# A change to a kernel

A Trainium2 kernel in raw Bass. Each change is traced through the code before it is run; then its result is given, and at the end why.

## The inputs

From the reference program:

~~~python
D_MODEL = 1024
BATCH = 1
SEQ = 512
DEPTH = 1
GRID_W = 64
CTX_LEN = 256
EPS = 1e-6
NA_HEADS = 8
HEAD_DIM = 64
NA_WIDTH = NA_HEADS * HEAD_DIM
NA_ROWS = 8
NA_COLS = 16
ROPE_THETA = 10000.0
SSD_HEADS = 8
SSD_HEAD_DIM = 64
SSD_WIDTH = SSD_HEADS * SSD_HEAD_DIM
SSD_GROUPS = 2
SSD_STATE = 128
SSD_CONV = 3
SSD_CHUNK = 128
GN = SSD_GROUPS * SSD_STATE
XBC_WIDTH = SSD_WIDTH + 2 * GN
MIX_WIDTH = NA_WIDTH + SSD_WIDTH
IN_WIDTH = 3 * NA_WIDTH + SSD_WIDTH + XBC_WIDTH + 2 * SSD_HEADS
D_FF = 2816
FFN_CONV = 3
N_MIXERS = 2
ATT_Q_HEADS = 16
ATT_KV_HEADS = 4
ATT_GROUP = ATT_Q_HEADS // ATT_KV_HEADS
ATT_HEAD_DIM = 64
WINDOW = 128
ATT_BLOCK = 128
REL_BUCKETS = 32
REL_MAX_DIST = 128
RET_HEADS = 4
RET_QK_DIM = D_MODEL // RET_HEADS
RET_V_DIM = 2 * RET_QK_DIM
RET_CHUNK = 128
ROPE_BASE = 10000.0
FFN_HIDDEN = -(-8 * D_MODEL // (3 * 256)) * 256
_drawn_inputs = setup_inputs
def setup_inputs(seed=0):
    out = dict(first_inputs(seed))
    for name, value in second_inputs(seed + 1).items():
        if name != "x":
            out[name + "_2"] = value
    return out
def setup_inputs(seed=0):
    import zlib
    import numpy as np
    out = dict(_drawn_inputs(seed))
    spreads = {}
    factors = {'ctx': 17.372,
     'rpb': 7.085,
     'ssd_conv_b': 8.0,
     'ssd_d': 8.0,
     'ffn_conv_b': 8.0,
     'att_sink_2': 8.0,
     'mix_norm_pre_2': 4.493,
     'mix_norm_post_2': 3.291,
     'ffn_norm_pre_2': 3.019,
     'ffn_norm_post_2': 4.415,
     'c_ctx': 5.075}
    for name, (base, spread) in spreads.items():
        noise = np.random.default_rng([zlib.crc32(name.encode()), seed]).standard_normal(out[name].shape)
        drawn = base * np.exp(spread * noise) if base else spread * noise
        out[name] = __import__('jax').numpy.asarray(drawn.astype(out[name].dtype))
    for name, factor in factors.items():
        out[name] = (out[name] * factor).astype(out[name].dtype)
    return out
~~~

## The kernel

This version passes the check below. Parts that the changes do not touch are left out, as marked.

~~~python
from contextlib import ExitStack
import concourse.bass as bass
import numpy as np
from concourse import mybir
ALU = mybir.AluOpType
ACT = mybir.ActivationFunctionType
F32 = mybir.dt.float32
F32R = mybir.dt.float32r
AX_X = mybir.AxisListType.X
P = 128
D = 1024
DC = D // P
S = 512
CTX = 256
ROWS = 8
EPS = 1e-6
# ... lines 17 to 19 left out
FF = 2816
FC = FF // P
# ... lines 22 to 24 left out
BLK = 2048
B_IN, B_OUT, B_UP, B_DOWN = 0, 12, 16, 38
B_QKV, B_O, B_UP2, B_DOWN2, B_END = 49, 55, 59, 81, 92
# ... lines 28 to 37 left out
for _n, _w in [("norm1", 8), ("norm2", 8), ("final", 8), ("mixpre", 8), ("mixpost", 8), ("ffnpre", 8),
               ("ffnpost", 8), ("ssdnorm", 4), ("conv", 32), ("d", 4), ("fconv", 4 * FC), ("adab", 48),
               ("adab2", 48), ("cvec", 16), ("c2", 8), ("sink", 16), ("dtb", 1), ("alog", 1), ("relb", 16)]:
    PCOL[_n] = (_at, _w)
# ... lines 42 to 48 stand in the diff
ARENA = 28672
A_HCTX, A_ACC1, A_VT, A_VCT, A_XSCT, A_BCT = 0, 2048, 6144, 8192, 9216, 10240
A_KT, A_KCT, A_X, A_XST, A_BT, A_CT, A_COS, A_SIN, A_TMP = 10752, 12800, 13824, 17920, 19968, 20992, 22016, 22528, 23040
A_QT, A_ZT, A_CON2 = 13824, 25088, 15872
# ... lines 53 to 59 stand in the diff
        self.eng, self.sem, self.n, self.turn = eng, sem, 0, 0
    def __call__(self, ins):
        self.n += 1
        ins.then_inc(self.sem, 1)
        self.eng.wait_ge(self.sem, self.n + self.turn)
    def loop(self, i, per):
        self.turn, self.per, self.at = i * per, per, self.n
# ... lines 67 to 69 left out
def build(nc, T):
    es = ExitStack()
    with es:
        def sb(name, shape, dt=F32):
            return es.enter_context(nc.sbuf_tensor(name, shape, dt))
        def sem(name):
            return es.enter_context(nc.semaphore(name))
        ps = [es.enter_context(nc.psum_tensor(f"bank{i}", [P, 512], F32)) for i in range(8)]
# ... lines 78 to 80 left out
        h_hi = sb("h_hi", [P, DC, S], F32R)
        h_lo = sb("h_lo", [P, DC, S], F32R)
        ada = sb("ada_ring", [P, 2 * BLK])
# ... lines 84 to 87 left out
        small = sb("small", [P, 1024])
# ... lines 89 to 99 left out
        def A(at, *dims):
            return view(arena, at, *dims)
        def par_(name, rows=P):
            return par[0:rows, PCOL[name][0]:PCOL[name][0] + PCOL[name][1]]
        def con_(name):
            return con[:, CCOL[name][0]:CCOL[name][0] + CCOL[name][1]]
        ident, trif, trib, ones = con_("ident"), con_("trif"), con_("trib"), con_("ones")
# ... lines 107 to 111 left out
        mod2 = view(small, 104, 48)
        silu_c2, gain3, gain4 = view(small, 152, DC), view(small, 160, DC), view(small, 168, DC)
        post1, post2 = view(small, 176, DC), view(small, 184, DC)
# ... lines 115 to 126 left out
        hi_done, lo_done = sem("hi_done"), sem("lo_done")
        half_used = sem("half_used")
# ... lines 129 to 131 left out
        silu_done, ada_used = sem("silu_done"), sem("ada_used")
        row_done, row_out, modt_done, mod_ready = sem("row_done"), sem("row_out"), sem("modt_done"), sem("mod_ready")
        dve_ch = sem("dve_chain")
        sq_done, sq_used, mean_done = sem("sq_done"), sem("sq_used"), sem("mean_done")
        xn_done, aff_done, h_low, hctx_ready = sem("xn_done"), sem("aff_done"), sem("h_low"), sem("hctx_ready")
        tap_done, tap_silu = sem("tap_done"), sem("tap_silu")
        dt_done, dt_act, dt_dve = sem("dt_done"), sem("dt_act"), sem("dt_dve")
        tr_done, tr_even, tr_odd = sem("tr_done"), sem("tr_even"), sem("tr_odd")
# ... lines 140 to 146 stand in the diff
        yn_done, xr_odd, out_odd = sem("yn_done"), sem("xr_odd"), sem("out_odd")
        at1 = {n: sem(f"att1_{n}") for n in ("zero", "scores", "top", "nmax", "probs", "rinv", "norm", "ptr", "pt", "pv", "ohi", "olo")}
        at2 = {n: sem(f"att2_{n}") for n in ("zero", "scores", "nmax", "probs", "sinkin", "sinke", "rinv", "norm",
                                              "ptr", "pt_act", "pt_dve", "pv", "ohi", "olo")}
        sd = {n: sem(f"ssd_{n}") for n in ("tr", "tok", "cs", "col", "wend", "xw", "st", "stf", "cb", "cbf", "bc",
                                           "dmin", "dexp", "e", "bcf", "m", "y", "yf", "yz", "sq", "mean", "root", "yn", "hi", "lo")}
        brow_dram = nc.dram_tensor("bias_rows", (16, 512), F32, kind="Internal").ap()
        copies_dram = nc.dram_tensor("bias_copies", (16, P, 512), F32, kind="Internal").ap()
# ... lines 155 to 161 stand in the diff
                                      A(A_CT, 2, S), A(A_ZT, 4, S))
        vkey, vctx, xtok, btok = A(A_VKEY, 8, 512), A(A_VCTX, 2, 512), A(A_XTOK, 6, 512), A(A_BTOK, 6, 256)
# ... lines 164 to 169 left out
        def load_ada(eng, src, c, off=0):
# ... lines 171 to 173 left out
        def load_block(sp, b, off=0, wait_pe=False):
# ... lines 175 to 180 left out
        def high(act, b, off=0):
            act.wait_ge(raw_in[b % 2], 16 * (b // 2 + 1) + off * 8)
            if b >= 2:
                act.wait_ge(half_used, 2 * (b - 1) + 2 * off)
            nc.scalar.activation(w_hi[b % 2][:], w_raw[b % 2][:], ACT.Copy).then_inc(hi_done, 1)
        def low(pool, b, off=0):
            pool.wait_ge(hi_done, b + 1 + off)
            if b >= 2:
                pool.wait_ge(half_used, 2 * (b - 1) + 2 * off)
            for q in range(4):
# ... lines 191 to 200 stand in the diff
                pe.wait_ge(lo_done, b + 1 + off)
# ... lines 202 to 210 stand in the diff
                pe.wait_ge(h_low, h_from + k + 1)
                for ft in (0, 1):
# ... lines 213 to 255 stand in the diff
            if k:
                dve.wait_ge(sq_used, k)
            if c == 0 and r >= 2:
                dve.wait_ge(mean_done, r)
            s = buf[:, 2, 0:n] if r != 1 else tmp[:, 3, 0:n]
            if c == 0:
                nc.vector.tensor_copy(s, buf[:, k % 2, 0:n]).then_inc(sq_used, 1)
            else:
                nc.vector.tensor_tensor(s, s, buf[:, k % 2, 0:n], ALU.add).then_inc(sq_used, 1)
        def mean(pe, r, buf, bank, n=S):
            pe.wait_ge(sq_used, 8 * r + 8)
            s = buf[:, 2, 0:n] if r != 1 else tmp[:, 3, 0:n]
# ... lines 268 to 286 stand in the diff
                src = xn[:, c % 2, :] if m else X[:, c, :]
                nc.scalar.activation(h_hi[:, c, :], src, ACT.Identity, bias=shift(c), scale=gain(c))
                if k >= 2:
# ... lines 290 to 296 stand in the diff
                    if k >= 2:
                        dve.wait_ge(aff_done, k - 1)
                    nc.vector.tensor_tensor(xn[:, c % 2, :], src[:, c, :], ps[bank][:, :], ALU.mult).then_inc(xn_done, 1)
                if c >= 1:
# ... lines 301 to 306 stand in the diff
        wdt_hi, wdt_lo = sb("w_dt_hi", [P, DC * 16], F32R), sb("w_dt_lo", [P, DC * 16], F32R)
        wdt_ready, hctx_scaled, xr_done, v2_done, v2_free, mod2_ready, wdt_h, vwin_ready = map(sem, (
            "wdt_ready", "hctx_scaled", "xr_done", "v2_done", "v2_free", "mod2_ready", "wdt_h", "vwin_ready"))
        F_OUT, F_UP, F_QKV, F_O, F_UP2 = 20, 28, 72, 84, 92
# ... lines 311 to 685 left out
                    last = nc.tensor.matmul(ps[7][:, c:c + 1], y_sq[:, f, :], con_("mean512")[:, 0:1], start=f == 0, stop=f == 3)
# ... lines 687 to 802 left out
        def _(sp):
# ... lines 804 to 838 left out
            sp.dma_start(XR, T["x"].rearrange("p (c n) -> p c n", c=DC)).then_inc(x_again, 16)
            with sp.Fori(0, 11) as i:
                for u in range(2):
                    load_block(sp, B_UP + u, 2 * i)
# ... lines 843 to 854 stand in the diff
            with sp.Fori(0, 3) as i:
# ... lines 856 to 868 left out
        def _(pool):
            def lows(b0, blocks):
                with pool.Fori(0, blocks // 2) as i:
                    low(pool, b0, 2 * i)
                    low(pool, b0 + 1, 2 * i)
# ... lines 874 to 877 left out
            nc.gpsimd.memset(A(A_QT, 4096), 0.0).then_inc(at1["zero"], 1)
# ... lines 879 to 893 stand in the diff
            lows(B_O + 2, 4)
# ... lines 895 to 903 left out
        def _(pe):
# ... lines 905 to 991 left out
            def tiles(b0, f0, turns):
                with pe.Fori(0, turns) as i:
                    for n in range(4):
                        pe.wait_ge(tile_free, f0 + n - 3 + 4 * i)
                        products(pe, b0 + n // 2, n % 2, ps[n], 2 * i)
# ... lines 997 to 1010 left out
            def lead_half(k0, k1):
                for k in range(k0, k1):
                    for n in range(4):
# ... lines 1014 to 1029 stand in the diff
                pe.wait_ge(sd["lo"], k - 3)
                for ft in (0, 1):
# ... lines 1032 to 1065 stand in the diff
                for f in range(2):
                    at = (t % 2) * 256 + f * 128
                    last = nc.tensor.transpose(ps[4 + t // 2][:, at:at + 128], vt2[:, f, t * 128:(t + 1) * 128], ident)
            last.then_inc(v2_done, 1)
            pe.wait_ge(v2_free, 4)
            pe.wait_ge(tile_free, F_O)
# ... lines 1072 to 1078 stand in the diff
                for t in range(4):
                    last = nc.tensor.matmul(ps[5][:, t:t + 1], SQ2[:, f % 2, t * P:(t + 1) * P], con_("mean")[:, 0:1],
# ... lines 1081 to 1084 left out
            spread(pe, 5, 5).then_inc(scale_out, 1)
            pe.wait_ge(tile_free, F_UP2)
            lead(pe, B_UP2, 24)
# ... lines 1088 to 1095 stand in the diff
            act.wait_ge(par_in, 16)
            nc.scalar.activation(silu_c, par_("cvec").rearrange("p (a b) -> p a b", b=2), ACT.Silu).then_inc(silu_done, 1)
            nc.scalar.activation(silu_c2, par_("c2"), ACT.Silu).then_inc(silu_done, 1)
            act.wait_ge(x_in, 16)
            for c in range(DC):
# ... lines 1101 to 1106 stand in the diff
                last = nc.scalar.activation(A(A_ACC1, 2048)[0:2, j * 512:(j + 1) * 512], ps[j][0:2, :], ACT.Copy)
# ... lines 1108 to 1118 left out
            for c in range(DC):
                nc.scalar.activation(HC[:, c, :], HC[:, c, :], ACT.Identity, bias=mod1[:, c, 1:2],
                                     scale=gain1[:, c, 1:2]).then_inc(hctx_ready, 1)
# ... lines 1122 to 1164 left out
            def gate(b0, f0, conv_taps, u, i=0):
                act.wait_ge(tile_free, f0 + 2 * u - 2 + 4 * i)
                act.wait_ge(half_used, 2 * b0 + 2 * u + 1 + 4 * i)
                buf, bank = HB2[:, u % 2, :], ps[2 * (u % 2)]
                if conv_taps:
                    j = 2 * i + u
                    nc.scalar.activation(buf, bank[:, :], ACT.Identity, bias=fconv[:, 3, bass.ds(j, 1)],
                                         scale=fconv[:, 1, bass.ds(j, 1)]).then_inc(tap_done, 1)
# ... lines 1173 to 1177 left out
            def glu(b0, f0, conv_taps, n):
# ... lines 1179 to 1181 left out
                gate(b0, f0, conv_taps, 20)
                for t in range(2):
# ... lines 1184 to 1201 stand in the diff
                if n % 2:
                    high(act, B_OUT + n // 2 + 2)
# ... lines 1204 to 1228 stand in the diff
                if n % 2:
                    high(act, B_O + n // 2 + 2)
            root(act, 4, 4)
            for f in range(DC):
# ... lines 1233 to 1236 left out
                squares(act, 5, f, XR[:, f, :], SQ2)
# ... lines 1238 to 1247 stand in the diff
            link = Chain(dve, dve_ch)
            def add_ada1(c):
                k, s = c % 8, c % 2
                dst = acc1[:, (c // 8 - 1) * BLK:(c // 8) * BLK]
# ... lines 1252 to 1254 left out
                if k == 0:
                    nc.vector.tensor_scalar(dst, src, by, None, ALU.mult).then_inc(ada_used, 1)
                else:
                    nc.vector.scalar_tensor_tensor(out=dst, in0=src, scalar=by, in1=dst, op0=ALU.mult, op1=ALU.add).then_inc(ada_used, 1)
# ... lines 1259 to 1276 stand in the diff
                nc.vector.scalar_tensor_tensor(out=buf[:, 0:n - 1], in0=src[:, 1:n], scalar=w[:, 2, m], in1=buf[:, 0:n - 1],
                                               op0=ALU.mult, op1=ALU.add).then_inc(done, 1)
# ... lines 1279 to 1408 left out
            for n in range(8):
# ... lines 1410 to 1475 stand in the diff
                                               op0=ALU.mult, op1=ALU.mult).then_inc(xr_done, 1)
            for n in range(12):
                dve.wait_ge(half_used, 2 * B_QKV + n + 1)
                bank = ps[n % 4]
                if n < 2:
                    dve.wait_ge(at2["zero"], 1)
                    for k in range(4):
                        to, of = slice(64 * (k % 2), 64 * (k % 2) + 64), slice(64 * (k // 2), 64 * (k // 2) + 64)
# ... lines 1484 to 1490 left out
            for t in range(4):
                src = ps[4 + t // 2][:, 256 * (t % 2):256 * (t % 2) + 256].rearrange("p (g n) -> p g n", g=4)
                nc.vector.tensor_copy(vtok2[:, t].rearrange("p g (b n) -> p g b n", b=2),
                                      src.unsqueeze(2).to_broadcast([P, 4, 2, 64])).then_inc(v2_free, 1)
            attention2_dve(dve, link)
# ... lines 1496 to 1502 stand in the diff
                                                   op0=ALU.mult, op1=ALU.mult).then_inc(yn_done, 1)
# ... lines 1504 to 1517 left out
            with dve.Fori(0, 10) as i:
# ... lines 1519 to 1534 stand in the diff
def t5_bucket(rel):
# ... lines 1536 to 1542 left out
def constants():
    i = np.arange(P)
    f32 = np.float32
# ... lines 1546 to 1552 stand in the diff
        start = np.clip(qc - NA_COLS // 2, 0, 64 - NA_COLS)
# ... lines 1554 to 1567 left out
def kernel(**inputs):
# ... lines 1569 to 1573 left out
    def tiles(w, order=None):
        t = w.reshape(DC, P, -1, P)
        if order is not None:
            t = t[:, :, order]
# ... lines 1578 to 1584 stand in the diff
    w = np.concatenate([
        tiles(w_in[:, :DT_COL], order), tiles(a["w_out"][0]), tiles(a["ffn_w_up"][0], pairs), down(a["ffn_w_down"][0]),
        tiles(a["att_w_qkv_2"][0], [8, 9, 10, 11] + list(range(8))), tiles(a["att_w_o_2"][0]),
# ... lines 1588 to 1594 stand in the diff
    p = {
# ... lines 1596 to 1629 left out
~~~

## The check

Each version is built for the chip and then run in the instruction-level simulator with its race detector on. The run must end, and the outputs must be finite and agree with the reference within bounds. A version can fail by a data race, a semaphore race, a deadlock, NaN or inf, wrong values, a read of memory that it has not written, or a refusal by the build. The simulator fills memory that was never written with NaN and refuses most reads of bytes that still belong to an earlier tile. The race detector takes semaphore waits and drains, with what follows from them, as order. Queue order serves between TensorE's matmuls and transposes, except in the row-tile case below; on another engine it does not order a compute instruction's write after an earlier compute instruction's read, whatever the distance. It also counts as data races, when nothing orders them, two engines on one PSUM bank and 32-partition quadrant, reads included; two matmuls from different row tiles of one tiling mode into one bank and quadrant; and two Pool instructions in which different Q7 cores both read or both write the same 16 partitions, the cores being counted from each operand's start partition. A wait on an engine's compute instruction covers its earlier compute instructions. Most reads of SBUF or PSUM bytes last written under another tensor's name are refused, padding included.

## Change 1, to the kernel above

~~~diff
--- before.py
+++ after.py
@@ -42,7 +42,7 @@
     _at += _w
 NPAR = _at
 CCOL, _at = {}, 0
-for _n, _w in [("ident", 128), ("trif", 128), ("trib", 128), ("ones", 128), ("mean", 128), ("mean512", 128), ("eps", 1)]:
+for _n, _w in [("ident", 128), ("trif", 128), ("trib", 128), ("ones", 128), ("mean", 128), ("mean512", 128), ("eps", 1), ("epseps", 1)]:
     CCOL[_n] = (_at, _w)
     _at += _w
 NCON = _at
@@ -53,7 +53,7 @@
 A_VCTX, A_VKEY, A_DTROW, A_XTOK, A_BTOK = 0, 2048, 22016, 6144, 22016
 A_VWIN, A_PROB, A_PT = 1024, [9216, 9728, 10240, 1024], [23552, 27136]
 A_HIN, A_XW, A_STATE, A_XDT, A_CS, A_CB, A_E = 2048, 0, 1024, 0, 10240, 14336, 22016
-A_XR, A_HID, A_ACC2, A_T, A_SQ = 0, 4096, 15360, 21504, 23552
+A_XR, A_HID, A_ROW2, A_T, A_SQ = 0, 4096, 15360, 21504, 23552
 A2_Q, A2_K, A2_BIAS, A2_PROB, A2_PT, A2_Y = 4096, 8192, 12288, 18432, 21504, 4096
 class Chain:
     def __init__(self, eng, sem):
@@ -140,7 +140,7 @@
         col_done, modb_ready = sem("col_done"), sem("modb_ready")
         brow_done, brow_sb, brow_out, copies_out = sem("brow_done"), sem("brow_sb"), sem("brow_out"), sem("copies_out")
         bias_in, bias2_in = sem("bias_in"), sem("bias2_in")
-        down_done, down_free = sem("down_done"), sem("down_free")
+        down_free = sem("down_free")
         low_chunks_read = sem("low_chunks_read")
         g_hi, g_split = sem("g_hi"), sem("g_split")
         out_ready, out_done = sem("out_ready"), sem("out_done")
@@ -155,7 +155,7 @@
         block = es.enter_context(nc.Block())
         row_slot = [ada[:, 0:BLK], ada[:, BLK:], A(A_ACC1, BLK), A(A_ACC1 + BLK, BLK)]
         X, XR, HC = A(A_X, DC, S), A(A_XR, DC, S), A(A_HCTX, DC, CTX)
-        acc1, acc2 = A(A_ACC1, 4096), A(A_ACC2, 6144)
+        acc1, row2 = A(A_ACC1, 4096), A(A_ROW2, 1024)
         HID, YN = A(A_HID, FC, S), A(A2_Y, DC, S)
         q1, kT, kcT, vT, vcT = view4(arena, A_QT, 4, 2, S), A(A_KT, 4, S), A(A_KCT, 4, CTX), A(A_VT, 4, S), A(A_VCT, 4, CTX)
         xsT, xscT, bT, bcT, cT, zT = (A(A_XST, 4, S), A(A_XSCT, 4, CTX), A(A_BT, 2, S), A(A_BCT, 2, CTX),
@@ -191,10 +191,10 @@
                 part = slice(q * 512, q * 512 + 512)
                 last = nc.gpsimd.tensor_tensor(w_lo[b % 2][:, part], w_raw[b % 2][:, part], w_hi[b % 2][:, part], ALU.subtract)
             last.then_inc(lo_done, 1)
-        def chunk_products(b, ft, bank, k):
+        def chunk_products(b, ft, bank, k, first=0, final=DC - 1):
             hi, lo = (w[b % 2][:, :].rearrange("p (f k n) -> p f k n", f=2, k=DC) for w in (w_hi, w_lo))
             for m, (w, x) in enumerate(((hi, h_hi), (hi, h_lo), (lo, h_hi))):
-                last = nc.tensor.matmul(bank[:, :], w[:, ft, k, :], x[:, k, :], start=k == 0 and m == 0, stop=k == DC - 1 and m == 2)
+                last = nc.tensor.matmul(bank[:, :], w[:, ft, k, :], x[:, k, :], start=k == first and m == 0, stop=k == final and m == 2)
             return last
         def products(pe, b, ft, bank, off=0):
             if ft == 0:
@@ -202,9 +202,19 @@
             for k in range(DC):
                 last = chunk_products(b, ft, bank, k)
             last.then_inc(half_used, 1)
-        def lead(pe, b, h_from, ctx_product=None):
+        def lead(pe, b, h_from, ctx_product=None, between=None):
             pe.wait_ge(lo_done, b + 1)
-            for k in range(DC):
+            for k in range(4):
+                pe.wait_ge(h_low, h_from + k + 1)
+                for ft in (0, 1):
+                    chunk_products(b, ft, ps[ft], k)
+            if between:
+                between()
+            pe.wait_ge(lo_done, b + 2)
+            for k in range(4):
+                for ft in (0, 1):
+                    chunk_products(b + 1, ft, ps[2 + ft], k)
+            for k in range(4, DC):
                 if k == DC - 1 and ctx_product:
                     ctx_product(0)
                     ctx_product(1)
@@ -213,43 +223,32 @@
                     last = chunk_products(b, ft, ps[ft], k)
                     if k == DC - 1:
                         last.then_inc(half_used, 1)
-            pe.wait_ge(lo_done, b + 2)
             for ft in (0, 1):
                 if ctx_product:
                     ctx_product(2 + ft)
-                for k in range(DC):
+                for k in range(4, DC):
                     last = chunk_products(b + 1, ft, ps[2 + ft], k)
                 last.then_inc(half_used, 1)
-        def down_products(pe, b, off, gslot, first, last_block):
+        def down_products(pe, b, off, gslot, first):
             pe.wait_ge(lo_done, b + 1 + off)
             hi, lo = (w[b % 2][:, :].rearrange("p (k f n) -> p k f n", k=2, f=DC) for w in (w_hi, w_lo))
-            def product(k, f):
-                for m, (w, x) in enumerate(((hi, h_hi), (hi, h_lo), (lo, h_hi))):
-                    last = nc.tensor.matmul(ps[f][:, :], w[:, k, f, :], x[:, 2 * gslot + k, :], start=first and k == 0 and m == 0,
-                                            stop=last_block and k == 1 and m == 2)
-                return last
-            if last_block:
+            for k in range(2):
                 for f in range(DC):
-                    a, b = product(0, f), product(1, f)
-                    if f < DC - 1:
-                        b.then_inc(down_done, 1)
-                    else:
-                        a.then_inc(half_used, 1)
-                        b.then_inc(half_used, 1)
-            else:
-                for k in range(2):
-                    for f in range(DC):
-                        last = product(k, f)
-                    last.then_inc(half_used, 1)
-        root_done, sink_ready, scale_done, scale_out, sqf_done, sqf_used, fold = map(sem, (
-            "root_done", "sink_ready", "scale_done", "scale_out", "sqf_done", "sqf_used", "fold"))
+                    for m, (w, x) in enumerate(((hi, h_hi), (hi, h_lo), (lo, h_hi))):
+                        last = nc.tensor.matmul(ps[f][:, :], w[:, k, f, :], x[:, 2 * gslot + k, :], start=first and k == 0 and m == 0,
+                                                stop=False)
+                last.then_inc(half_used, 1)
+        root_done, sink_ready, scale_done, scale_out, sqf_done, sqf_used, res_mean, res_root, res_scale = map(sem, (
+            "root_done", "sink_ready", "scale_done", "scale_out", "sqf_done", "sqf_used", "res_mean", "res_root", "res_scale"))
+        row2_done, row2_out, root_final, mod2_part = map(sem, ("row2_done", "row2_out", "root_final", "mod2_part"))
+        final_eps, warm, dots = small[:, 320:328], small[:, 328:329], small[:, 332:336]
         rcol = {r: small[:, 1000:1004] for r in range(7)}
-        rcol[1], fcol, f_root, both_scale = small[:, 1016:1018], small[:, 1004:1008], small[:, 1008:1012], small[:, 1012:1016]
-        def squares(act, r, c, src, buf, n=S):
+        rcol[1], res_col = small[:, 1016:1018], small[:, 1012:1016]
+        def squares(act, r, c, src, buf, n=S, scale=1.0):
             k = 8 * r + c
             if k >= 2:
                 act.wait_ge(sq_used, k - 1)
-            nc.scalar.activation(buf[:, k % 2, 0:n], src, ACT.Square).then_inc(sq_done, 1)
+            nc.scalar.activation(buf[:, k % 2, 0:n], src, ACT.Square, scale=scale).then_inc(sq_done, 1)
         def add_squares(dve, r, c, buf, n=S):
             k = 8 * r + c
             dve.wait_ge(sq_done, k + 1)
@@ -268,19 +267,33 @@
             for t in range(n // P):
                 last = nc.tensor.matmul(ps[bank][:, t:t + 1], s[:, t * P:(t + 1) * P], con_("mean")[:, 0:1], start=True, stop=True)
             last.then_inc(mean_done, 1)
-        def root(act, r, bank, n=S):
+        def mean_head(pe, r, buf, bank):
+            pe.wait_ge(sq_used, 8 * r + 7)
+            for t in range(4):
+                nc.tensor.matmul(ps[bank][:, t:t + 1], buf[:, 2, t * P:(t + 1) * P], con_("mean")[:, 0:1], start=t == 0, stop=False)
+        def mean_last(pe, r, buf, bank):
+            pe.wait_ge(sq_done, 8 * r + 8)
+            for t in range(4):
+                last = nc.tensor.matmul(ps[bank][:, t:t + 1], buf[:, 1, t * P:(t + 1) * P], con_("mean")[:, 0:1], start=False, stop=t == 3)
+                if t == 2:
+                    last.then_inc(sq_used, 1)
+            last.then_inc(mean_done, 1)
+        def sqrt_table():
+            nc.scalar.activation(warm, con_("eps"), ACT.Sqrt)
+        def root(act, r, bank, n=S, eps="eps"):
             act.wait_ge(mean_done, r + 1)
-            nc.scalar.activation(rcol[r], ps[bank][:, 0:n // P], ACT.Sqrt, bias=con_("eps")).then_inc(root_done, 1)
+            nc.scalar.activation(rcol[r], ps[bank][:, 0:n // P], ACT.Sqrt, bias=con_(eps)).then_inc(root_done, 1)
         def scale_of(dve, r):
             dve.wait_ge(root_done, r + 1)
             nc.vector.reciprocal(rcol[r], rcol[r]).then_inc(scale_done, 1)
         def spread(pe, r, bank, n=S, of=None):
-            pe.wait_ge(scale_done, r + 1)
+            if of is None:
+                pe.wait_ge(scale_done, r + 1)
             col = rcol[r] if of is None else of
             for t in range(n // P):
                 last = nc.tensor.matmul(ps[bank][:, t * P:(t + 1) * P], col[:, t:t + 1].to_broadcast([P, P]), ident, start=True, stop=True)
             return last
-        def affine(act, m, gain, shift, xn, hb):
+        def affine(act, m, gain, shift, xn, hb, aside=None):
             for c in range(DC):
                 k = 8 * m + c
                 act.wait_ge(xn_done, k + 1)
@@ -290,7 +303,9 @@
                     act.wait_ge(h_low, k - 1)
                 nc.scalar.activation(hb[:, c % 2, :], src, ACT.Identity, bias=shift(c),
                                      scale=gain(c)).then_inc(aff_done, 1)
-        def normalise(dve, m, src, xn, hb, bank):
+                if c == 2 and aside:
+                    aside()
+        def normalise(dve, m, src, xn, hb, bank, aside=None):
             for c in range(DC + 1):
                 if c < DC:
                     k = 8 * m + c
@@ -301,6 +316,8 @@
                     dve.wait_ge(aff_done, 8 * m + c)
                     nc.vector.tensor_tensor(h_lo[:, c - 1, :], hb[:, (c - 1) % 2, :], h_hi[:, c - 1, :],
                                             ALU.subtract).then_inc(h_low, 1)
+                if c == 4 and aside:
+                    aside()
         SQ1, SQ2, SQF = A(A_TMP, 3, 512), A(A_SQ, 3, 512), view(ada, 0, 3, 512)
         HB1 = A(A_BT, 2, 512)
         XN2, HB2 = A(A_T, 2, 512), A(A_T + 1024, 2, 512)
@@ -843,12 +860,14 @@
                     load_ada(sp, T["ada2"][bass.ds(u + 2 * i, 1)].rearrange("a p n -> p (a n)"), 24 + u, 2 * i)
             for u in range(2):
                 load_block(sp, B_DOWN + u)
+            for u in range(2):
                 load_ada(sp, T["ada2"][22 + u], 46 + u)
             with sp.Fori(0, 5) as i:
                 for u in range(2):
                     load_block(sp, B_DOWN + 2 + u, 2 * i)
             load_block(sp, 50)
             sp.wait_ge(mod2_ready, 1)
+            sp.wait_ge(g_split, 11)
             src = bass.AP(tensor=copies_dram.tensor, offset=P - 1, ap=[[511, P], [512 * P, QH], [1, 384]])
             sp.wait_ge(copies_out, 16)
             sp.dma_start(A(A2_BIAS, QH, 384), src).then_inc(bias2_in, 16)
@@ -879,15 +898,27 @@
             lows(4, B_OUT - 2)
             attention1_pool(pool)
             ssd_pool()
-            lows(B_OUT + 2, 36)
-            for f in range(DC):
+            lows(B_OUT + 2, 32)
+            def plain_sum(f):
                 pool.wait_ge(sqf_done, f + 1)
                 if f == 0:
                     nc.gpsimd.tensor_copy(SQF[:, 2, :], SQF[:, 0, :]).then_inc(sqf_used, 1)
                 else:
                     pool.wait_ge(sqf_used, f)
                     nc.gpsimd.tensor_tensor(SQF[:, 2, :], SQF[:, 2, :], SQF[:, f % 2, :], ALU.add).then_inc(sqf_used, 1)
+            low(pool, B_DOWN + 8)
+            low(pool, B_DOWN + 9)
+            for f in range(3):
+                plain_sum(f)
+            low(pool, B_DOWN + 10)
+            plain_sum(3)
+            plain_sum(4)
+            low(pool, B_QKV)
+            plain_sum(5)
+            plain_sum(6)
+            pool.wait_ge(g_split, 11)
             nc.gpsimd.memset(A(A2_K, 4096), 0.0).then_inc(at2["zero"], 1)
+            plain_sum(7)
             lows(B_O - 5, 6)
             low(pool, B_O + 1)
             attention2_pool(pool)
@@ -1014,16 +1045,34 @@
                         chunk_products(B_OUT + n // 2, n % 2, ps[n], k)
             def rest(b0, f0, turns):
                 tiles(b0 + 2, f0 + 4, turns - 1)
-            def down(b0, g0):
+            def down(b0, g0, r):
                 for t in (0, 1):
                     pe.wait_ge(g_split, g0 + t + 1)
-                    down_products(pe, b0 + t, 0, t, t == 0, False)
-                with pe.Fori(0, 4) as i:
+                    down_products(pe, b0 + t, 0, t, t == 0)
+                with pe.Fori(0, 2) as i:
                     for t in (2, 3):
-                        pe.wait_ge(g_split, g0 + t + 1 + 2 * i)
-                        down_products(pe, b0 + t, 2 * i, t % 2, False, False)
-                pe.wait_ge(g_split, g0 + 11)
-                down_products(pe, b0 + 10, 0, 0, False, True)
+                        pe.wait_ge(g_split, g0 + t + 3 + 2 * i)
+                        down_products(pe, b0 + t, 2 * i, t % 2, False)
+                pe.wait_ge(g_split, g0 + 9)
+                down_products(pe, b0 + 6, 0, 0, False)
+                pe.wait_ge(lo_done, b0 + 8)
+                for k in (4, 5, 6, 7, 2, 3, 0, 1):
+                    if k in (2, 0):
+                        pe.wait_ge(g_split, g0 + (10 if k == 2 else 11))
+                    for ft in (0, 1):
+                        last = chunk_products(b0 + 7, ft, ps[ft], k, None, 1)
+                        if k == 1:
+                            last.then_inc(half_used, 1)
+                for f in range(2, DC):
+                    b = b0 + 7 + f // 2
+                    if f % 2 == 0:
+                        pe.wait_ge(lo_done, b + 1)
+                    for k in range(DC):
+                        last = chunk_products(b, f % 2, ps[f], k, None, DC - 1)
+                        if f == DC - 1 and k == 5:
+                            mean_head(pe, r, SQ2, 4)
+                    last.then_inc(half_used, 1)
+                mean_last(pe, r, SQ2, 4)
             y_spread(pe)
             lead_half(0, 4)
             for k in range(4, DC):
@@ -1032,34 +1081,33 @@
                     last = chunk_products(B_OUT, ft, ps[ft], k)
                     if k == DC - 1:
                         last.then_inc(half_used, 1)
+            for k in range(DC):
+                last = nc.tensor.matmul(ps[5 + k // 4][:, k % 4 * P:(k % 4 + 1) * P], silu_c2[:, k:k + 1].to_broadcast([P, P]), ident,
+                                        start=True, stop=True)
+            last.then_inc(row2_done, 1)
             for ft in (0, 1):
                 for k in range(4, DC):
                     last = chunk_products(B_OUT + 1, ft, ps[2 + ft], k)
                 last.then_inc(half_used, 1)
             rest(B_OUT, F_OUT, 2)
-            mean(pe, 2, SQ2, 4)
+            mean_head(pe, 2, SQ2, 4)
+            mean_last(pe, 2, SQ2, 4)
             spread(pe, 2, 4).then_inc(scale_out, 1)
             pe.wait_ge(tile_free, F_UP)
             lead(pe, B_UP, 8)
             tiles(B_UP + 2, F_UP + 4, 9)
             last_turn(B_UP + 20, F_UP + 40)
             pe.wait_ge(tile_free, F_QKV)
-            down(B_DOWN, 0)
-            pe.wait_ge(down_free, 1)
-            pe.wait_ge(ada_used, 48)
-            for f in range(48):
-                last = nc.tensor.matmul(ps[0][:, f:f + 1], acc2[:, f * 128:(f + 1) * 128], ones[:, 0:1], start=True, stop=True)
-            last.then_inc(col_done, 1)
-            pe.wait_ge(down_free, 8)
+            down(B_DOWN, 0, 3)
+            spread(pe, 3, 5).then_inc(scale_out, 1)
             pe.wait_ge(sqf_used, 8)
             for t in range(4):
-                nc.tensor.matmul(ps[4][:, 4 + t:5 + t], SQF[:, 2, t * P:(t + 1) * P], con_("mean")[:, 0:1], start=True, stop=True)
-            mean(pe, 3, SQ2, 4)
-            pe.wait_ge(fold, 4)
-            spread(pe, 3, 5, of=both_scale).then_inc(scale_out, 1)
-            spread(pe, 3, 6).then_inc(scale_out, 1)
-            pe.wait_ge(mod2_ready, 1)
-            lead(pe, B_QKV, 16)
+                last = nc.tensor.matmul(ps[4][:, 4 + t:5 + t], SQF[:, 2, t * P:(t + 1) * P], con_("mean")[:, 0:1], start=True, stop=True)
+            last.then_inc(res_mean, 1)
+            def residual_spread():
+                pe.wait_ge(res_scale, 1)
+                spread(pe, 3, 6, of=res_col).then_inc(scale_out, 1)
+            lead(pe, B_QKV, 16, between=residual_spread)
             rest(B_QKV, F_QKV, 3)
             pe.wait_ge(tile_free, F_QKV + 4)
             for t in range(4):
@@ -1072,7 +1120,8 @@
             attention2_pe(pe)
             pe.wait_ge(at2["olo"], 2 * NG)
             tiles(B_O, F_O, 2)
-            mean(pe, 4, SQ2, 4)
+            mean_head(pe, 4, SQ2, 4)
+            mean_last(pe, 4, SQ2, 4)
             spread(pe, 4, 4).then_inc(scale_out, 1)
             for f in range(DC):
                 pe.wait_ge(sq_done, 40 + f + 1)
@@ -1088,8 +1137,7 @@
             tiles(B_UP2 + 2, F_UP2 + 4, 9)
             last_turn(B_UP2 + 20, F_UP2 + 40)
             pe.wait_ge(tile_free, F_UP2 + 44)
-            down(B_DOWN2, 11)
-            mean(pe, 6, SQ2, 4)
+            down(B_DOWN2, 11, 6)
             spread(pe, 6, 4).then_inc(scale_out, 1)
         @block.scalar
         def _(act):
@@ -1101,6 +1149,9 @@
                 squares(act, 0, c, X[:, c, :], SQ1)
             act.wait_ge(con_in, 16)
             root(act, 0, 4)
+            nc.scalar.activation(final_eps, par_("final"), ACT.Square).then_inc(root_final, 1)
+            act.wait_ge(root_final, 1)
+            nc.scalar.activation(final_eps, final_eps, ACT.Sqrt, bias=con_("eps")).then_inc(root_final, 1)
             high(act, 0)
             act.wait_ge(ada_used, 8)
             for j in range(4):
@@ -1184,18 +1235,42 @@
                     act.wait_ge(low_chunks_read, n)
                     nc.scalar.activation(h_hi[:, 2 * t:2 * t + 2, :], HID[:, 2 * t:2 * t + 2, :], ACT.Copy).then_inc(g_hi, 1)
                 gate(b0, f0, conv_taps, 21)
-            def hidden_high(b0, t, off=0):
-                act.wait_ge(half_used, 2 * b0 + (2 * (t - 1) if t >= 2 else 0) + 2 * off)
-                src = HID[:, bass.ds(2 * t + 2 * off, 2), :]
-                nc.scalar.activation(h_hi[:, 2 * (t % 2):2 * (t % 2) + 2, :], src, ACT.Copy).then_inc(g_hi, 1)
-            def down_act(b0, f_end):
+            def hidden_high(chunk, slot):
+                nc.scalar.activation(h_hi[:, slot:slot + 2, :], HID[:, chunk, :], ACT.Copy).then_inc(g_hi, 1)
+            def down_act(b0, f_end, squares_of, blocks_after):
                 act.wait_ge(tile_free, f_end)
+                act.wait_ge(half_used, 2 * b0)
+                hidden_high(slice(18, 20), 4)
+                hidden_high(slice(20, 22), 6)
                 high(act, b0 + 2)
-                with act.Fori(0, 4) as i:
+                with act.Fori(0, 2) as i:
                     for t in (2, 3):
-                        hidden_high(b0, t, 2 * i)
+                        act.wait_ge(half_used, 2 * b0 + 2 * (t - 1) + 4 * i)
+                        hidden_high(bass.ds(2 * t + 4 * i, 2), 2 * (t % 2))
                         high(act, b0 + t + 1, 2 * i)
-                hidden_high(b0, 10)
+                act.wait_ge(half_used, 2 * b0 + 10)
+                hidden_high(slice(12, 14), 0)
+                high(act, b0 + 7)
+                act.wait_ge(half_used, 2 * b0 + 12)
+                hidden_high(slice(16, 18), 2)
+                act.wait_ge(half_used, 2 * b0 + 14)
+                hidden_high(slice(14, 16), 0)
+                sqrt_table()
+                high(act, b0 + 8)
+                high(act, b0 + 9)
+                for f in range(3):
+                    squares_of(f)
+                high(act, b0 + 10)
+                squares_of(3)
+                squares_of(4)
+                if blocks_after:
+                    high(act, b0 + 11)
+                for f in range(5, DC):
+                    squares_of(f)
+            sqrt_table()
+            for k in range(2):
+                act.wait_ge(row2_done, 1)
+                nc.scalar.activation(row2[:, 512 * k:512 * k + 512], ps[5 + k][:, :], ACT.Copy).then_inc(row2_out, 1)
             for n in range(8):
                 act.wait_ge(tile_free, F_OUT + n + 1)
                 squares(act, 2, n, XR[:, n, :], SQ2)
@@ -1204,25 +1279,27 @@
             root(act, 2, 4)
             affine(act, 1, lambda c: gain2[:, c:c + 1], lambda c: modb[:, 8 + c:9 + c], XN2, HB2)
             glu(B_UP, F_UP, True, 1)
-            down_act(B_DOWN, F_QKV)
-            high(act, 49)
-            high(act, 50)
-            for f in range(DC):
+            def both_squares(f):
                 act.wait_ge(down_free, f + 1)
-                squares(act, 3, f, XR[:, f, :], SQ2)
+                squares(act, 3, f, XR[:, f, :], SQ2, scale=final_eps[:, f:f + 1])
                 if f == 0:
                     act.wait_ge(ada_used, 48)
                 if f >= 2:
                     act.wait_ge(sqf_used, f - 1)
-                nc.scalar.activation(SQF[:, f % 2, :], XR[:, f, :], ACT.Square, scale=par_("final")[:, f:f + 1]).then_inc(sqf_done, 1)
-            root(act, 3, 4)
-            act.wait_ge(fold, 2)
-            nc.scalar.activation(f_root, fcol, ACT.Sqrt, bias=con_("eps")).then_inc(fold, 1)
+                nc.scalar.activation(SQF[:, f % 2, :], XR[:, f, :], ACT.Square).then_inc(sqf_done, 1)
+            act.wait_ge(root_final, 2)
+            down_act(B_DOWN, F_QKV, both_squares, True)
+            root(act, 3, 4, eps="epseps")
+            high(act, B_QKV + 1)
             act.wait_ge(mod2_ready, 1)
-            affine(act, 2, lambda c: gain3[:, c:c + 1], lambda c: mod2[:, c:c + 1], XN2, HB2)
+            def residual_root():
+                act.wait_ge(res_mean, 1)
+                nc.scalar.activation(res_col, ps[4][:, 4:8], ACT.Sqrt, bias=con_("eps")).then_inc(res_root, 1)
+            affine(act, 2, lambda c: gain3[:, c:c + 1], lambda c: mod2[:, c:c + 1], XN2, HB2, residual_root)
             for b in range(B_QKV, B_O):
                 high(act, b + 2)
             attention2_act(act)
+            sqrt_table()
             for n in range(8):
                 act.wait_ge(tile_free, F_O + n + 1)
                 squares(act, 4, n, YN[:, n, :], SQ2)
@@ -1238,10 +1315,10 @@
             root(act, 5, 5)
             affine(act, 3, lambda c: gain4[:, c:c + 1], lambda c: mod2[:, 24 + c:25 + c], XN2, HB2)
             glu(B_UP2, F_UP2, False, 2)
-            down_act(B_DOWN2, F_UP2 + 44)
-            for f in range(DC):
+            def last_squares(f):
                 act.wait_ge(down_free, 8 + f + 1)
                 squares(act, 6, f, YN[:, f, :], SQ2)
+            down_act(B_DOWN2, F_UP2 + 44, last_squares, False)
             root(act, 6, 4)
         @block.vector
         def _(dve):
@@ -1259,18 +1336,14 @@
             def add_ada2(j, off=0):
                 s = j % 2
                 dve.wait_ge(ada_in[s], 16 * ((24 + j) // 2 - 3) + 8 * off)
-                dst = acc2[:, bass.ds(256 * j + 256 * off, 256)]
-                for k in range(8):
-                    src = ada[:, s * BLK + k * 256:s * BLK + (k + 1) * 256]
-                    if k == 0:
-                        link(nc.vector.tensor_scalar(dst, src, silu_c2[:, 0:1], None, ALU.mult))
-                        continue
-                    ins = nc.vector.scalar_tensor_tensor(out=dst, in0=src, scalar=silu_c2[:, k:k + 1], in1=dst,
-                                                         op0=ALU.mult, op1=ALU.add)
-                    if k < 7:
-                        link(ins)
-                    else:
-                        ins.then_inc(ada_used, 1)
+                for f in range(2):
+                    src = ada[:, s * BLK + f * D:s * BLK + (f + 1) * D]
+                    last = nc.vector.tensor_tensor_reduce(out=src, in0=src, in1=row2, scale=1.0, scalar=0.0, op0=ALU.mult,
+                                                          op1=ALU.add, accum_out=dots[:, 2 * s + f:2 * s + f + 1])
+                last.then_inc(ada_used, 1)
+                dve.wait_ge(ada_used, 24 + j + 1 + off)
+                two = bass.ds(2 * j + 2 * off, 2)
+                nc.vector.tensor_tensor(mod2[:, two], dots[:, 2 * s:2 * s + 2], par_("adab2")[:, two], ALU.add).then_inc(mod2_part, 1)
             def outer_taps(buf, src, w, m, n, done):
                 link(nc.vector.scalar_tensor_tensor(out=buf[:, 1:n], in0=src[:, 0:n - 1], scalar=w[:, 0, m], in1=buf[:, 1:n],
                                                     op0=ALU.mult, op1=ALU.add))
@@ -1410,66 +1483,69 @@
                 dve.wait_ge(half_used, 2 * B_OUT + n + 1)
                 nc.vector.scalar_tensor_tensor(out=XR[:, n, :], in0=ps[n % 4][:, :], scalar=modb[:, n:n + 1], in1=XR[:, n, :],
                                                op0=ALU.mult, op1=ALU.add).then_inc(tile_free, 1)
-                add_squares(dve, 2, n, SQ2)
+                if n < DC - 1:
+                    add_squares(dve, 2, n, SQ2)
             scale_of(dve, 2)
             dve.wait_ge(scale_out, 3)
             normalise(dve, 1, XR, XN2, HB2, 4)
-            def hidden_low(g0, t, off=0):
-                dve.wait_ge(g_hi, g0 + t + 1 + off)
-                part = slice(2 * (t % 2), 2 * (t % 2) + 2)
-                nc.vector.tensor_tensor(h_lo[:, part, :], HID[:, bass.ds(2 * t + 2 * off, 2), :], h_hi[:, part, :],
-                                        ALU.subtract).then_inc(g_split, 1)
+            def hidden_low(n, chunk, slot):
+                dve.wait_ge(g_hi, n)
+                nc.vector.tensor_tensor(h_lo[:, slot:slot + 2, :], HID[:, chunk, :], h_hi[:, slot:slot + 2, :], ALU.subtract)\
+                    .then_inc(g_split, 1)
             def gated(u, i=0):
                 j, buf, bank = 2 * i + u, HB2[:, u % 2, :], 2 * (u % 2)
                 dve.wait_ge(tap_done, 14 + u + 1 + 2 * i)
                 outer_taps(buf, ps[bank], fconv, bass.ds(j, 1), S, tile_free)
-                add_ada2(u, 2 * i)
+                if u < 2:
+                    add_ada2(u, 2 * i)
                 dve.wait_ge(tap_silu, 14 + u + 1 + 2 * i)
                 dve.wait_ge(half_used, 2 * B_UP + 2 * u + 2 + 4 * i)
                 nc.vector.tensor_tensor(HID[:, bass.ds(j, 1), :].rearrange("p a n -> p (a n)"), buf, ps[bank + 1][:, :],
                                         ALU.mult).then_inc(tile_free, 1)
+            dve.wait_ge(row2_out, 2)
             with dve.Fori(0, 10) as i:
-                link.loop(i, 2 * 8)
+                link.loop(i, 2)
                 gated(0, i)
                 gated(1, i)
                 link.end(10)
             gated(20)
-            hidden_low(0, 0)
-            hidden_low(0, 1)
+            hidden_low(1, slice(0, 2), 0)
+            hidden_low(2, slice(2, 4), 2)
             gated(21)
             def down_dve(g0, with_ada):
+                hidden_low(g0 + 3, slice(18, 20), 4)
+                hidden_low(g0 + 4, slice(20, 22), 6)
+                if with_ada:
+                    add_ada2(20)
+                    add_ada2(21)
+                with dve.Fori(0, 2) as i:
+                    for t in (2, 3):
+                        hidden_low(g0 + t + 3 + 2 * i, bass.ds(2 * t + 4 * i, 2), 2 * (t % 2))
                 if with_ada:
                     add_ada2(22)
                     add_ada2(23)
-                with dve.Fori(0, 4) as i:
-                    hidden_low(g0, 2, 2 * i)
-                    hidden_low(g0, 3, 2 * i)
-                hidden_low(g0, 10)
+                    dve.wait_ge(mod2_part, 24)
+                    link(nc.vector.scalar_tensor_tensor(out=gain3, in0=mod2[:, 8:16], scalar=1.0, in1=par_("mixpre"), op0=ALU.add, op1=ALU.mult))
+                    nc.vector.tensor_tensor(gain3, gain3, par_("final"), ALU.mult)
+                    nc.vector.scalar_tensor_tensor(out=gain4, in0=mod2[:, 32:40], scalar=1.0, in1=par_("ffnpre"), op0=ALU.add, op1=ALU.mult)
+                    nc.vector.tensor_tensor(post1, mod2[:, 16:24], par_("mixpost"), ALU.mult)
+                    nc.vector.tensor_tensor(post2, mod2[:, 40:48], par_("ffnpost"), ALU.mult).then_inc(mod2_ready, 1)
+                hidden_low(g0 + 9, slice(12, 14), 0)
+                hidden_low(g0 + 10, slice(16, 18), 2)
+                hidden_low(g0 + 11, slice(14, 16), 0)
             down_dve(0, True)
             for f in range(DC):
-                dve.wait_ge(*((down_done, f + 1) if f < DC - 1 else (half_used, 2 * B_QKV)))
+                dve.wait_ge(half_used, 2 * (B_DOWN + 7) + f + 1)
                 nc.vector.scalar_tensor_tensor(out=XR[:, f, :], in0=ps[f][:, :], scalar=modb[:, 24 + f:25 + f], in1=XR[:, f, :],
                                                op0=ALU.mult, op1=ALU.add).then_inc(down_free, 1)
-                if f:
-                    add_squares(dve, 3, f - 1, SQ2)
-            add_squares(dve, 3, 7, SQ2)
-            dve.wait_ge(col_done, 2)
-            link(nc.vector.tensor_tensor(mod2, ps[0][:, 0:48], par_("adab2"), ALU.add))
-            link(nc.vector.scalar_tensor_tensor(out=gain3, in0=mod2[:, 8:16], scalar=1.0, in1=par_("mixpre"), op0=ALU.add, op1=ALU.mult))
-            nc.vector.tensor_tensor(gain3, gain3, par_("final"), ALU.mult)
-            nc.vector.scalar_tensor_tensor(out=gain4, in0=mod2[:, 32:40], scalar=1.0, in1=par_("ffnpre"), op0=ALU.add, op1=ALU.mult)
-            nc.vector.tensor_tensor(post1, mod2[:, 16:24], par_("mixpost"), ALU.mult)
-            nc.vector.tensor_tensor(post2, mod2[:, 40:48], par_("ffnpost"), ALU.mult).then_inc(mod2_ready, 1)
+                if f < DC - 1:
+                    add_squares(dve, 3, f, SQ2)
+            def residual_scale():
+                dve.wait_ge(res_root, 1)
+                nc.vector.reciprocal(res_col, res_col).then_inc(res_scale, 1)
             scale_of(dve, 3)
-            dve.wait_ge(scale_done, 4)
-            nc.vector.tensor_tensor(fcol, rcol[3], rcol[3], ALU.mult).then_inc(fold, 1)
-            dve.wait_ge(fold, 1)
-            nc.vector.tensor_tensor(fcol, fcol, ps[4][:, 4:8], ALU.mult).then_inc(fold, 1)
-            dve.wait_ge(fold, 3)
-            link(nc.vector.reciprocal(both_scale, f_root))
-            nc.vector.tensor_tensor(both_scale, both_scale, rcol[3], ALU.mult).then_inc(fold, 1)
             dve.wait_ge(scale_out, 4)
-            normalise(dve, 2, XR, XN2, HB2, 5)
+            normalise(dve, 2, XR, XN2, HB2, 5, residual_scale)
             dve.wait_ge(scale_out, 5)
             for f in range(DC):
                 nc.vector.scalar_tensor_tensor(out=XR[:, f, :], in0=XR[:, f, :], scalar=par_("final")[:, f:f + 1], in1=ps[6][:, :],
@@ -1496,7 +1572,8 @@
             for n in range(8):
                 dve.wait_ge(half_used, 2 * B_O + n + 1)
                 nc.vector.tensor_copy(YN[:, n, :], ps[n % 4][:, :]).then_inc(tile_free, 1)
-                add_squares(dve, 4, n, SQ2)
+                if n < DC - 1:
+                    add_squares(dve, 4, n, SQ2)
             def add_normed(r, bank, post, done):
                 for f in range(DC):
                     nc.vector.scalar_tensor_tensor(out=YN[:, f, :], in0=YN[:, f, :], scalar=post[:, f:f + 1], in1=ps[bank][:, :],
@@ -1519,16 +1596,15 @@
                 gated2(0, i)
                 gated2(1, i)
             gated2(20)
-            hidden_low(11, 0)
-            hidden_low(11, 1)
+            hidden_low(12, slice(0, 2), 0)
+            hidden_low(13, slice(2, 4), 2)
             gated2(21)
             down_dve(11, False)
             for f in range(DC):
-                dve.wait_ge(*((down_done, 7 + f + 1) if f < DC - 1 else (half_used, 2 * B_END)))
+                dve.wait_ge(half_used, 2 * (B_DOWN2 + 7) + f + 1)
                 nc.vector.tensor_copy(YN[:, f, :], ps[f][:, :]).then_inc(down_free, 1)
-                if f:
-                    add_squares(dve, 6, f - 1, SQ2)
-            add_squares(dve, 6, 7, SQ2)
+                if f < DC - 1:
+                    add_squares(dve, 6, f, SQ2)
             scale_of(dve, 6)
             dve.wait_ge(scale_out, 8)
             add_normed(6, 4, post2, out_ready)
@@ -1546,7 +1622,7 @@
     trif = (i[:, None] <= i[None, :]).astype(f32)
     con = np.concatenate([np.eye(P, dtype=f32), trif, np.ascontiguousarray(trif.T), np.ones((P, P), f32),
                           np.full((P, P), 1.0 / D, f32), np.full((P, P), 1.0 / 512, f32),
-                          np.full((P, 1), EPS, f32)], axis=1)
+                          np.full((P, 1), EPS, f32), np.full((P, 1), EPS * EPS, f32)], axis=1)
     mask = np.zeros((P, 3, 8, 32), f32)
     for t in range(4):
         qc = 16 * t + np.arange(16)
@@ -1578,7 +1654,8 @@
         n = t.shape[2]
         return t.reshape(DC, P, n // 2, 2, P).transpose(2, 1, 3, 0, 4).reshape(n // 2, P, BLK)
     def down(w):
-        return w.reshape(FC // 2, 2, P, D).transpose(0, 2, 1, 3).reshape(FC // 2, P, BLK)
+        by_chunk = w[:14 * P].reshape(7, 2, P, D).transpose(0, 2, 1, 3).reshape(7, P, BLK)
+        return np.concatenate([by_chunk, tiles(w[14 * P:])])
     w_in = a["w_in"][0]
     order = [COLS[kind] // P + j for kind, j in KINDS]
     pairs = [x for j in range(FC) for x in (j, FC + j)]
@@ -1588,7 +1665,7 @@
         tiles(a["ffn_w_in_2"][0], pairs), down(a["ffn_w_out_2"][0])])
     wdt = w_in[:, DT_COL:].reshape(DC, P, 16).transpose(1, 0, 2).reshape(P, DC * 16)
     ada1 = a["ada_w"][0].reshape(DC, P, 3, BLK).transpose(2, 0, 1, 3).reshape(24, P, BLK)
-    ada2 = a["ada_w_2"][0].reshape(DC, P, 24, 256).transpose(2, 1, 0, 3).reshape(24, P, BLK)
+    ada2 = a["ada_w_2"][0].reshape(D, 24, 2, P).transpose(1, 3, 2, 0).reshape(24, P, BLK)
     f32 = np.float32
     conv = np.concatenate([a["ssd_conv_w"][0], a["ssd_conv_b"]])
     fconv = np.concatenate([a["ffn_conv_w"][0], a["ffn_conv_b"]])
~~~

### Trace

1. Hunks, in order.
 - `con` gains column `epseps`, and acc2 becomes `row2` (15360 to 16384).
 - `down_done` and `fold` go.
 - `chunk_products` gains first/final. `lead` is reordered, with a `between` hook.
 - `down_products` is simplified. New semaphores: `res_*`, `row2_*`, `root_final`, `mod2_part`. New `small` columns: 320:328, 328, 332:336.
 - `mean_head`/`mean_last`, `sqrt_table` and the `aside` hooks are added.
 - sp: `load_ada` order and a `g_split` wait. Pool: lows interleaved with plain sums.
 - PE: the down loop is rebuilt, with row2 in banks 5 and 6. ACT: `down_act` and final_eps. DVE: `add_ada2` by dot product, `hidden_low`, residual scale.
 - Host: `down` layout, `ada2` layout, `con`.

2. Host layouts. `w[14 * P:]` holds 8 chunks, so `tiles` gives 4 blocks. With 7 by chunk that is 11, as before. Block B_DOWN+7+j holds outputs f=2j, 2j+1, with k over chunks 14..21. `chunk_products` reads `x[:, k, :]`, so slot k must hold chunk 14+k.

3. Slots of h. ACT puts 18:20 in slot 4, 20:22 in 6, 12:14 in 0, 16:18 in 2 and 14:16 in 0. The final slots 0..7 are therefore chunks 14..21, as needed. The first seven blocks use slots 0,2,0,2,0,2,0 for chunks 0..13, which matches `2 * gslot`.

4. Overwriting slots (H = 2*b0). t=2,i=0 waits H+2 (block b0 done, slot 0 free); t=3 waits H+4; i=1 waits H+6 and H+8. Chunks 12:14 wait H+10, 16:18 wait H+12 (block b0+5, the last reader of slot 2), and 14:16 wait H+14 (block b0+6). Slots 4..7 wait `half_used` 2*b0, so every up product has finished. `hidden_low` follows `g_hi`, inheriting this order.

5. Counts. g_hi is 2+2+4+3 = 11. DVE waits 1,2,3,4, then t+3+2i = 5,6,7,8, then 9,10,11. PE waits g_split 1,2, then 5..8, then 9, then 10 before k=2 and 11 before k=0; k=4..7 need 4, already met. All agree.

6. half_used in the tail. Block 45 increments twice at k=1, then f=2..7 once each, so the total is 2*49 after block 48. DVE waits `2 * (B_DOWN + 7) + f + 1` = 91..98, exact. Start flags: `first=None` never restarts, so accumulation continues.

7. Deadlock in the tail? high(45) waits H+12 and needs blocks up to 43, whose highs and lows come earlier. high(46) needs H+14. high(47) needs block 45, which needs g_split 11, issued earlier on ACT and DVE. high(48) needs f=3 and high(49) needs f=5. Squares 0..2 need products f≤2 from block 46, whose low comes before Pool's sums. Pool's low(49) precedes plain_sum(5); ACT square 6 needs only sqf_used 5, which is sum 4. No cycle.

8. sp: load_ada 46 waits for add_ada2(20), which now follows hidden_low 3 and 4. Those need only g_hi 3 and 4, which ACT issues before `high(act, b0 + 2)`, the first to need a block sp has yet to load. The chain is open-ended.

9. Bank 4 in the tail. `mean_head` runs inside f=7 and writes the bank DVE read for f=4. It waits sq_used 8r+7, issued by DVE after its f=6 add, hence after that read. `start=t == 0` clears the bank's bits, so t=1..3 overwrite and `mean_last` adds; the Trainium skill's PSUM page states both.

10. mean_last increments sq_used on t==2, before t==3 has read slot 1. Could ACT overwrite slot 1 early? The next square sits after `root`, which waits `mean_done` from t==3. The sums per round stay 7+1 = 8, and PE has waited for 7 first, so increments are ordered.

11. SQF's mean writes bank 4 columns 4..7 while ACT might read columns 0..3. PE's preceding `spread(pe, 3, 5)` waits scale_done 4, behind that ACT read. The start clears bits, not data. That same wait replaces `down_free 8` for banks 0..3, 5 and 6.

12. Hooks. PE issues res_mean, then lead k<4 needing h_low 20. DVE issues the fourth h_low in c=4 before its aside. ACT's aside after c=2 needs only res_mean. res_root, res_scale and the spread follow. scale_out reaches 4, then 5. No circle.

13. `lead` waits lo_done b+2 earlier. For B_UP, B_QKV and B_UP2, highs 17, 50 and 60 precede the affine. Banks 2 and 3 are free by tile_free F_UP, scale_done 4 and F_UP2. For the first lead the surrounding ACT lines and `ctx_product` are left out.

14. add_ada2. row2[., k*128+p] = silu_c2[p,k]; ada2's transpose gives [24,128,2,D], so the dots equal columns 2j and 2j+1. The total is 20 in the loop plus 20..23. j=23 waits ada_in 320. `ada_used` 24+j+1+off covers both accumulator writes before the add. Are dots rewritten two turns later before being read? The j+1 wait is on a later DVE instruction, which covers the read. One link per `gated` gives `link.loop(i, 2)`.

15. row2 bytes: HID ends at 4096+11264 = 15360, so there is no overlap. ACT writes after row2_done, which PE issues after the last sd["lo"], so the SSD work is finished; DVE waits row2_out 2. The bias DMA over 12288..18432 waits mod2_ready (row2 reads) and g_split 11 (HID reads). Pool's memset waits g_split 11 too.

16. Arithmetic. rs/sqrt(rs²M+eps) = 1/sqrt(M+eps·m+eps²), which is the mean of x²(final²+eps) plus eps². The Square's scale sqrt(final²+eps) and bias `epseps` give it. res_col is 1/sqrt(m+eps) from the plain squares. final_eps is guarded by root_final 1 and 2.

17. Small columns 320..336 and the builder's `tensor_tensor_reduce` signature cannot be checked against left-out lines. Its operands are all in SBUF, which is legal.

18. No fault follows from the printed lines. The riskiest access is the early `mean_head` write into bank 4, closed by `pe.wait_ge(sq_used, 8 * r + 7)`. The version is expected to pass; the remaining risk is in the first lead and the new `small` columns.

Verdict before the run: it passes the check (chance of passing: 76 in 100).

### Result

The version passed the check.

## Why change 1 passed

A near version deadlocked:

~~~text
DeadlockException: Deadlock detected!
simulate(): machine quiescent with 17 timeline(s) still parked — deadlock:
  core 0 I-179: parked on SemWait { wait: SyncWait { sync_type: semaphore, id: 124, ant_name: Some("ada_used"), wait_mode: sem_ge_imm, wait_value: Some(45), wait_reg: None }, receive_overhead_ns: 0 }
  core 0 I-2926: parked on SemWait { wait: SyncWait { sync_type: semaphore, id: 156, ant_name: Some("g_split"), wait_mode: sem_ge_reg, wait_value: None, wait_reg: Some("PE_tmp_2922") }, receive_overhead_ns: 12 }
[cut]
~~~

From that version to this one:

~~~diff
--- before.py
+++ after.py
@@ -1283,9 +1283,10 @@
                 act.wait_ge(down_free, f + 1)
                 squares(act, 3, f, XR[:, f, :], SQ2, scale=final_eps[:, f:f + 1])
+                if f == 0:
+                    act.wait_ge(ada_used, 48)
                 if f >= 2:
                     act.wait_ge(sqf_used, f - 1)
                 nc.scalar.activation(SQF[:, f % 2, :], XR[:, f, :], ACT.Square).then_inc(sqf_done, 1)
             act.wait_ge(root_final, 2)
-            act.wait_ge(ada_used, 48)
             down_act(B_DOWN, F_QKV, both_squares, True)
             root(act, 3, 4, eps="epseps")
~~~

The fragile place is where ACT waits for the end of the ada2 reads. `SQF` is a view of the `ada` ring, so its first write must follow `add_ada2(22)`, the last user of ring slot 0. `act.wait_ge(ada_used, 48)` ensures this.

In this version `add_ada2(20)` comes after `hidden_low(g0 + 3, ...)` and `hidden_low(g0 + 4, ...)`. The last two calls follow the loop that needs `g_hi` 5 to 8. All of those `g_hi` increments come from ACT inside `down_act`.

The near version waited for 48 before `down_act`. DVE's 20 loop calls bring `ada_used` to 24+20 = 44. DVE then needs `g_hi` 3, and ACT cannot issue it. The message fits: I-179 wants `ada_used` 45, likely `load_ada` for block 46 reusing the slot of 44. I-2926 is PE's register wait on `g_split`, likely the first 5, with 2 reached. The cut list does not print the ACT and DVE waits.

Here the wait sits under `if f == 0:` in `both_squares`, after all 11 `g_hi` increments and before the first `SQF` write. The deciding rule comes from the code: a wait must not precede, on its engine, the increments it depends on.

On a chip. No chip run of this version is shown, and a pass in the simulator leaves that open.

The trace in hindsight. Step 8 came closest: it shows that `add_ada2(20)` needs only `g_hi` 3 and 4, which ACT issues before any block still to be loaded. Step 7 traced the highs and squares but never named ACT's wait for `ada_used` 48, the line the near version misplaced. Step 18 put the greatest risk at bank 4 instead. The recount of `g_hi` (11), `half_used` (91 to 98) and `ada_in` (320) holds. Steps 13 and 17 rested on left-out lines: the first `lead`, the `small` columns and the `tensor_tensor_reduce` signature. The pass settles these for the build and the simulator only.

To carry over. When work is moved behind another engine's signals, list every wait on that work's counter and check that each waiting engine has already issued the signals the work now needs. Here that means `ada_used` 48 against `g_hi` 3 to 8.
